# A change to a kernel

A Trainium2 kernel in raw Bass. Each change is traced through the code before it is run; then its result is given, and at the end why.

## The inputs

From the reference program:

~~~python
D_MODEL = 1024
BATCH = 1
SEQ = 512
DEPTH = 1
DEC_BATCH = 8
DEC_SEQ = 8
PAST_LEN = 4096
PAGE_SIZE = 128
EPS = 1e-6
D_FF = ((8 * D_MODEL // 3 + 127) // 128) * 128
GLA_WIDTH = D_MODEL // 2
GLA_HEADS = 4
GLA_DV = GLA_WIDTH // GLA_HEADS
GLA_DK = GLA_DV // 2
GLA_QK_WIDTH = GLA_HEADS * GLA_DK
GLA_GATE_RANK = 16
GLA_TAU = 16.0
GLA_CHUNK = 16
S5_WIDTH = D_MODEL - GLA_WIDTH
S5_P = 16
S5_GROUPS = S5_WIDTH // S5_P
S5_N = 64
S5_DT_MIN = 0.001
S5_DT_MAX = 0.1
MIX_WIDTH = GLA_WIDTH + S5_WIDTH
CROSS_HEADS = 4
CROSS_DH = D_MODEL // CROSS_HEADS
MEM_LEN = 256
IN_SIZES = (GLA_QK_WIDTH, GLA_QK_WIDTH, GLA_WIDTH, GLA_GATE_RANK, GLA_WIDTH, S5_WIDTH)
IN_WIDTH = sum(IN_SIZES)
SPLIT_POINTS = tuple(int(s) for s in np.cumsum(IN_SIZES)[:-1])
kernel_name = "hymba_gla_s5_macaron_decode_step"
~~~

The reference program's inputs, by name, type and shape:

~~~text
x_prompt: float32 [1, 512, 1024]
x_sample: float32 [8, 8, 1024]
state_gla: float32 [1, 8, 4, 64, 128]
state_s5_re: float32 [1, 8, 32, 64]
state_s5_im: float32 [1, 8, 32, 64]
cache_mem_k: float32 [1, 8, 256, 4, 256]
cache_mem_v: float32 [1, 8, 256, 4, 256]
mem_prompt: float32 [1, 256, 1024]
g_ffn1: float32 [1, 1024]
w_ffn1_gu: float32 [1, 1024, 5632]
w_ffn1_down: float32 [1, 2816, 1024]
g_mix: float32 [1, 1024]
w_in: float32 [1, 1024, 2064]
w_gla_gate: float32 [1, 16, 256]
b_gla_gate: float32 [1, 256]
g_gla_out: float32 [1, 128]
s5_lambda_re: float32 [1, 32, 64]
s5_lambda_im: float32 [1, 32, 64]
s5_log_dt: float32 [1, 32]
s5_b_re: float32 [1, 32, 64, 16]
s5_b_im: float32 [1, 32, 64, 16]
s5_c_re: float32 [1, 32, 16, 64]
s5_c_im: float32 [1, 32, 16, 64]
s5_d: float32 [1, 32, 16]
s5_w_glu: float32 [1, 32, 16, 16]
s5_b_glu: float32 [1, 32, 16]
w_out: float32 [1, 1024, 1024]
g_cross: float32 [1, 1024]
g_mem: float32 [1, 1024]
w_cq: float32 [1, 1024, 1024]
w_ckv: float32 [1, 1024, 2048]
w_co: float32 [1, 1024, 1024]
g_ffn2: float32 [1, 1024]
w_ffn2_gu: float32 [1, 1024, 5632]
w_ffn2_down: float32 [1, 2816, 1024]
g_final: float32 [1024]
~~~

## The kernel

This version passes the check below. Parts that the changes do not touch are left out, as marked.

~~~python
import math
from contextlib import ExitStack
import concourse.bass as bass
from concourse import mybir
F32 = mybir.dt.float32
F32R = mybir.dt.float32r
I32 = mybir.dt.int32
ALU = mybir.AluOpType
ACT = mybir.ActivationFunctionType
AX = mybir.AxisListType.X
P = 128
D = 1024
KD = D // P
TP, NB, BT = 512, 8, 8
# ... lines 15 to 18 left out
F = 2816
FT = F // P
# ... lines 21 to 27 left out
G, N5, P5 = 32, 64, 16
L5 = 8
# ... lines 30 to 38 left out
MW = 10752
# ... lines 40 to 42 left out
def hymba_kernel(nc, A, O, consts):
    with ExitStack() as ctx:
# ... lines 45 to 50 left out
        def S(name):
            if name not in sems:
                sems[name] = ctx.enter_context(nc.semaphore(name))
            return sems[name]
# ... lines 55 to 74 left out
        sq = sb("sq", [P, 2, T])
# ... lines 76 to 80 left out
        AR = sb("AR", [P, 16 * T + MW])
        PR = AR[:, 0:16 * T].rearrange("p (f t) -> p f t", t=T)
        MM = AR[:, 16 * T:16 * T + MW]
        def view(base, at, *dims):
            n = 1
            for d in dims:
                n *= d
            v = base[:, at:at + n]
            if len(dims) == 1:
                return v
            names = "abcd"[:len(dims)]
            return v.rearrange(f"p ({' '.join(names)}) -> p {' '.join(names)}",
                               **{k: d for k, d in zip(names[1:], dims[1:])})
        PS = ctx.enter_context(nc.psum_tensor("PS", [P, 8, 512], F32))
        def bank(b, *dims, at=0, rows=P):
            n = 1
            for d in dims:
                n *= d
            v = PS[0:rows, :, :].rearrange("p b n -> p (b n)")[:, b * 512 + at:b * 512 + at + n]
            if len(dims) == 1:
                return v
            names = "abcd"[:len(dims)]
            return v.rearrange(f"p ({' '.join(names)}) -> p {' '.join(names)}",
                               **{k: d for k, d in zip(names[1:], dims[1:])})
        zb = gua[:, 1:3, :]
        QP = view(Hs, 0, 2, T)
        KS = PR[:, 6:8, :]
        TOT = {1: zb, 2: gs.rearrange("p (f n) -> p f n", f=2), 4: view(MM, 10384, 2, T // 4), 8: view(MM, 8896, 2, T // 8),
# ... lines 109 to 128 left out
        CA = view(MM, 0, G, L5 + 1, P5)
        tc = view(MM, 4608, G, C5P)
        sg = view(MM, 6656, G, C5P)
        sm = view(cst, C_SCAN, 15, G)
        x0 = view(MM, 9776, NB, G)
        s1 = view(MM, 10032, NB, G)
# ... lines 135 to 137 left out
        bU, bV, BV, Bb = (view(AR, 512 * i, G, P5) for i in range(4))
        cU, cV = (view(AR, 2048 + 512 * i, G, P5) for i in range(2))
        pr, pi = (view(AR, 3072 + 288 * i, G, L5 + 1) for i in range(2))
        prr, pir = (view(AR, 3648 + 256 * i, G, L5) for i in range(2))
        x0s = view(AR, 4160, NB, G)
        dd = AR[0:P5, 4416:4416 + G]
        prep = AR[:, 4448:5120]
        WT = view(AR, 5120, G, L5, P5)
# ... lines 146 to 197 left out
        A11, A12, S1, S2, S4, A22, S3 = range(7)
# ... lines 199 to 209 left out
        xdiag = sq[:, 0, :]
        xin = view(MM, 0, NT, D)
        row_means, roots, row_tmp = mst[:, 6:6 + NT], mst[:, 12:12 + NT], mst[:, 18:18 + NT]
        groups = []
# ... lines 214 to 220 left out
        def ffn(which):
            f0 = 0
            for i, nf in enumerate(FGROUPS):
                add("gu", A[f"w_ffn{which}_gu"], 2 * nf, KD, 0, (f0 * P, F + f0 * P, P), f0=f0 + (which - 1) * FT,
                    seven=2 * PLAIN.get((which, i), 0))
                add("down", A[f"w_ffn{which}_down"], KD, nf, f0 * P, (0, P, 2 * P),
# ... lines 227 to 232 left out
        add("down", A["w_out"], KD, KD, 0, (0, P, 2 * P), norm=2, half=False)
        add("q", A["w_cq"], KD, KD, 0, (0, P, 2 * P))
        add("down", A["w_co"], KD, KD, 0, (0, P, 2 * P), norm=3, half=False)
# ... lines 236 to 241 left out
        FIRST_UNIT = [0]
# ... lines 243 to 249 left out
        def after(v):
# ... lines 251 to 265 left out
        mm_done = S("mm_done")
        ps_free = S("ps_free")
        sq_ready, acc_ready = S("sq_ready"), S("acc_ready")
        x_hi, x_lo = S("x_hi"), S("x_lo")
        acc_zero = S("acc_zero")
        ss, rt, r_ready = S("ss"), S("rt"), S("r_ready")
        g_scaled, g_act, hid, hid_hi, hid_lo = (S(n) for n in (
            "g_scaled", "g_act", "hid", "hid_hi", "hid_lo"))
        gla_out, s5_out, kv_out = S("gla_out"), S("s5_out"), S("kv_out")
# ... lines 275 to 281 stand in the diff
            return 3 * r if r <= 4 else 12 + 2 * (r - 4)
        block = ctx.enter_context(nc.Block())
        class Mark:
            def __init__(self, eng):
                self.eng, self.n = eng, {}
            def __call__(self, ins, name, by=1):
                ins.then_inc(S(name), by)
                self.n[name] = self.n.get(name, 0) + by
                self.eng.wait_ge(S(name), self.n[name])
# ... lines 291 to 293 left out
        def _(e):
# ... lines 295 to 297 left out
            def parameters(i):
                with nc.allow_non_contiguous_dma(reason="16-column rows of w_in, small parameters"):
                    if i == 1:
# ... lines 301 to 303 left out
                        e.dma_start(sm[:, 0, :], A["s5_log_dt"].broadcast_to([P, G])).then_inc(S("d_s5"), 16)
# ... lines 305 to 356 left out
            for n in range(4, groups[W_O]["n0"] + 4):
# ... lines 358 to 371 left out
                if 0 <= s0 < L5:
                    e.wait_ge(S("tt_zero"), 1)
                    e.wait_ge(S("dve_points"), POINT["ktd_ok"])
                    for s in (s0, s0 + 1):
                        e.dma_start(TT[P5 * s:P5 * s + P5, :, P5 * s:P], Kt[:, :, 0:P - P5 * s]).then_inc(S("tt_in"), 16)
                if n == groups[KV]["n0"] + 5:
# ... lines 378 to 380 left out
                    e.wait_ge(S("dve_points"), POINT["s1o_ok"])
# ... lines 382 to 411 left out
        def _(e):
# ... lines 413 to 417 left out
            def sums(m):
# ... lines 419 to 423 left out
                for k in range(KD - 1 if m == 4 else KD):
# ... lines 425 to 427 left out
                    e.tensor_tensor(acc[:, 0:T], acc[:, 0:T], sq[:, k % 2, :], ALU.add).then_inc(acc_ready, 1)
            mark = Mark(e)
            TTT, TSC = e.tensor_tensor, e.tensor_scalar
            def own(ins):
                mark(ins, "pool_own")
            def point(ins, value):
                ins.then_inc(S("pool_points"), 1)
                e.wait_ge(S("pool_points"), value)
            def mul(o, a, b):
                own(TTT(o, a, b, ALU.mult))
# ... lines 438 to 442 left out
            def exp(o, x, k, pw):
# ... lines 444 to 446 left out
                for part in (LN2_HI, LN2_LO):
                    own(TSC(pw, k, -part, None, ALU.mult))
                    own(TTT(x, x, pw, ALU.add))
                poly(o, x, [1.0 / math.factorial(i) for i in range(8, -1, -1)])
                own(TSC(k, k, 127.0, 8388608.0, ALU.add, ALU.mult))
                own(e.tensor_copy(pw.bitcast(I32), k))
                mul(o, o, pw)
            def times(o_r, o_i, a_r, a_i, b_r, b_i, u, v):
                mul(u, a_r, b_r)
                mul(v, a_i, b_i)
                own(TTT(o_r, u, v, ALU.subtract))
                mul(u, a_r, b_i)
                mul(v, a_i, b_r)
                own(TTT(o_i, u, v, ALU.add))
            def one_col(t, j):
                return t[:, :, j:j + 1].rearrange("p g a -> p (g a)")
            def wide(t, n):
                return t[:, :, None].broadcast_to([P, G, n])
            def s5_chain():
                dt, dr, th, mag, r8, sn, cs, lr, li, t0, t1, t2, fr, fi = (sm[:, i, :] for i in range(14))
                e.wait_ge(S("prep_in"), 4)
# ... lines 468 to 470 left out
                mul(dr, dt, lr)
                mul(th, dt, li)
                own(TSC(t1, th, 1.0 / TWO_PI, None, ALU.mult))
                own(TSC(t1, t1, ROUND, None, ALU.add))
                own(TSC(t1, t1, -ROUND, None, ALU.add))
                for part in (PI_A, PI_B, PI_C):
                    own(TSC(t0, t1, -part, None, ALU.mult))
                    own(TTT(th, th, t0, ALU.add))
                own(TSC(th, th, 0.5, None, ALU.mult))
                exp(mag, dr, t1, t2)
                mul(r8, mag, mag)
                mul(r8, r8, r8)
                mul(r8, r8, r8)
                mul(t0, th, th)
                poly(t1, t0, [(-1.0) ** i / math.factorial(2 * i + 1) for i in range(7, -1, -1)])
                mul(t1, t1, th)
                poly(t2, t0, [(-1.0) ** i / math.factorial(2 * i) for i in range(8, -1, -1)])
                mul(sn, t1, t2)
                own(TSC(sn, sn, 2.0, None, ALU.mult))
                mul(cs, t1, t1)
                own(TSC(cs, cs, -2.0, 1.0, ALU.mult, ALU.add))
            def s5_parameters():
                dt, dr, th, mag, r8, sn, cs, lr, li, t0, t1, t2, fr, fi = (sm[:, i, :] for i in range(14))
                own(e.memset(pr[:, :, 0:1], 1.0))
                own(e.memset(pi[:, :, 0:1], 0.0))
                ar, ai = one_col(pr, 1), one_col(pi, 1)
                mul(ar, mag, cs)
                mul(ai, mag, sn)
                own(TSC(t1, ar, -1.0, None, ALU.add))
                mul(fr, t1, lr)
                mul(t2, ai, li)
                own(TTT(fr, fr, t2, ALU.add))
                mul(fr, fr, sm[:, 14, :])
                mul(fi, ai, lr)
                mul(t2, t1, li)
                own(TTT(fi, fi, t2, ALU.subtract))
                mul(fi, fi, sm[:, 14, :])
                for w in (1, 2, 4):
                    times(pr[:, :, w + 1:2 * w + 1], pi[:, :, w + 1:2 * w + 1], pr[:, :, 1:w + 1], pi[:, :, 1:w + 1],
                          pr[:, :, w:w + 1].broadcast_to([P, G, w]), pi[:, :, w:w + 1].broadcast_to([P, G, w]),
                          view(prep, 0, G, w), view(prep, 256, G, w))
                for d, src in ((prr, pr), (pir, pi)):
                    own(e.tensor_copy(d, src[:, :, 0:L5][:, :, ::-1]))
                e.wait_ge(S("d_s5"), 16 * 12)
                own(TSC(bV[0:64], bV[0:64], -1.0, None, ALU.mult))
                tb = view(prep, 0, G, P5)
                mul(Bb, bU, wide(fr, P5))
                mul(tb, bV, wide(fi, P5))
                own(TTT(Bb, Bb, tb, ALU.add))
# ... lines 520 to 540 stand in the diff
                    times(t0, t1, cs, sn, cs, sn, t2, dr)
                    mul(t2, t0, t0)
                    mul(dr, t1, t1)
                    own(TTT(t2, t2, dr, ALU.add))
# ... lines 545 to 568 stand in the diff
                    e.wait_ge(S("hi_ok"), 4 * v + 1)
                    TTT(operands(v, A11, 2, 1), raw[:, n % 4, :].rearrange("p (s x) -> p s x", s=2),
                        operands(v, A11, 2, 0).bitcast(F32), ALU.subtract).then_inc(S("lo_a"), 1)
                    e.wait_ge(S("hi_ok"), 4 * v + 4)
                    TTT(operand(v, A22, 1), raw[:, (n + 1) % 4, 512:1024].rearrange("p (k n) -> p k n", k=HK),
                        operand(v, A22, 0).bitcast(F32), ALU.subtract).then_inc(S("lo_a"), 1)
            plain_lows(0)
            s5_chain()
            plain_lows(1)
            e.wait_ge(S("pr_done"), 7 * FIRST_FFN2)
# ... lines 579 to 587 stand in the diff
            point(TSC(PR[:, 4:6, :], PR[:, 4:6, :], DK ** -0.5, None, ALU.mult), POINT["q_ok"])
            e.wait_ge(S("cst_in"), 48)
            e.wait_ge(S("u2_ok"), 3)
            e.wait_ge(S("u2_a"), 2)
            point(TTT(keep5, sm[:, 4, :][:, :, None].broadcast_to([P, G, C5P]),
                chunk_keep[:, None, :].broadcast_to([P, G, C5P]), ALU.mult), POINT["keep_ok"])
            e.wait_ge(S("d_ok"), 5)
            e.memset(wglu, 0.0).then_inc(S("tt_zero"), 1)
            e.wait_ge(S("dve_points"), POINT["scan_ok"])
            mark(e.memset(XS[:, :, 0:1], 0.0), "xs_ends")
            mark(e.tensor_copy(XS[:, :, C5P:C5], x0.rearrange("p b g -> p g b")), "xs_ends")
# ... lines 599 to 601 left out
            e.wait_ge(S("pe_points"), POINT["s1_mm"])
# ... lines 603 to 607 left out
            for c in range(4):
                e.tensor_copy(qz[:, :, c::4, BT * c:BT * c + BT],
                              qT[:, :, TP:T].rearrange("p f (b t) -> p f b t", b=NB)[:, :, c::4, :]).then_inc(S("qz_ok"), 1)
            e.wait_ge(S("qz_ok"), 4)
            e.wait_ge(S("s_mm"), 4)
            e.memset(PTz, 0.0).then_inc(S("pool_points"), 1)
# ... lines 614 to 618 left out
        def _(e):
# ... lines 620 to 622 left out
            def dense(n, par, K, xa, xb, width=TH, parts=2, ready=None, inside=None, each=None, ahead=False):
# ... lines 624 to 626 left out
                b0 = 6 if ahead else 2 * par
                last = None
                for i in range(K):
# ... lines 630 to 632 left out
                    for wi, (w, x) in enumerate(((wh, xa), (wh, xb), (wl, xa))):
                        for j in range(parts):
                            last = mm(bank(b0 + j, width), w[:, par, k * P:(k + 1) * P],
# ... lines 636 to 692 left out
            def s5_turn():
                e.wait_ge(S("d_s5"), 16 * 12)
                for j in range(4):
                    last = e.transpose(bank(5, P, at=j * P), nat[:, j, :], ident)
                last.then_inc(S("pe_points"), 1)
                e.wait_ge(S("x0n_in"), 64)
                for j in range(2):
                    e.transpose(bank(6, P, at=j * P), x0n[:, j, :], ident)
# ... lines 701 to 708 stand in the diff
                    for j in range(4):
                        last = e.transpose(bank(4 + r % 2, P, at=j * P), WT[:, 4 * r + j, :, :].rearrange("p s q -> p (s q)"), ident)
                    last.then_inc(S("win_mm"), 1)
                    if r == 1:
                        for i in range(8):
                            for q in range(4):
                                g = 8 * q + i
                                last = mm(PS[32 * q:32 * q + P5, 6 + i // 4, (i % 4) * P:(i % 4 + 1) * P], Bb[:, g, :],
                                          CA[:, g, 0:L5, :].rearrange("p j q -> p (j q)"), skip_group_check=True)
# ... lines 718 to 724 left out
            def unit(v):
                n, first, U = units[v], v in FIRST_UNIT, u_bank(v)
                lo, hi, lo_t, hi_t = slice(0, HK), slice(HK, KD), slice(0, TH), slice(TH, T)
                base = HK if v >= FIRST_FFN2 else 0
                e.wait_ge(S("lo_a"), 2 * v + 1)
                if v == 0:
                    e.wait_ge(S("prep_in"), 4)
# ... lines 732 to 735 left out
                product(v, A11, U, xh[:, lo, lo_t], xl[:, lo, lo_t])
# ... lines 737 to 742 left out
                product(v, S1, 2, tok_h[:, :, 0, :], tok_l[:, :, 0, :])
# ... lines 744 to 746 left out
                product(v, S2, U, tok_h[:, :, 2, :], tok_l[:, :, 2, :], begins=False)
                e.wait_ge(S("e_ok"), 4 * v + 2)
                product(v, S4, 2, xh[:, hi, hi_t], xl[:, hi, hi_t], begins=False)
# ... lines 750 to 753 left out
                product(v, S3, U, tok_h[:, :, 1, :], tok_l[:, :, 1, :], begins=False)
            def seven_group(i, within=None, each=None):
# ... lines 756 to 758 left out
                for b in range(KD):
# ... lines 760 to 763 left out
                    dense(groups[gi]["n0"] + b, b % 2, groups[gi]["K"], yh, yl, ready=(hid_lo, groups[gi - 1]["f0"]) if b == 0 else None,
# ... lines 765 to 780 left out
            dense_group(5, yh, yl, ready=(hid_lo, groups[4]["f0"]))
            s5_matrices()
            def gate_rank(k0):
                if k0 == 0:
                    e.wait_ge(S("dve_points"), POINT["wzg_ok"])
# ... lines 786 to 794 left out
            def turn_u(s):
                if s == 0:
                    e.wait_ge(ps_free, seq(groups[W_IN]["n0"]) + 6)
                    e.wait_ge(S("dve_points"), POINT["zg_ok"])
# ... lines 799 to 803 left out
            def turn_u2(r):
                if r == 0:
                    e.wait_ge(S("ut_ok"), L5 // 2)
                    e.wait_ge(S("ut_v"), L5 // 2)
# ... lines 808 to 830 left out
            def s5_outputs(r):
                if r == 0:
                    e.wait_ge(S("tt_in"), 16 * L5)
# ... lines 834 to 846 left out
            def turn_z(s):
                if s == 0:
                    e.wait_ge(S("dve_points"), POINT["s1_ok"])
# ... lines 850 to 858 left out
            def turn_v(j):
                if j == 0:
                    e.wait_ge(ps_free, seq(groups[W_IN + 1]["n0"]) + 6)
                    e.wait_ge(S("dve_points"), POINT["s1o_ok"])
# ... lines 863 to 872 left out
            def glu(f):
                if f == 0:
                    e.wait_ge(S("zt_ok"), L5 // 2)
                    e.wait_ge(S("zt_a"), L5 // 2)
# ... lines 877 to 924 left out
            def level(r):
                if r == 0:
                    e.wait_ge(S("pool_points"), POINT["q_ok"])
# ... lines 928 to 930 left out
                else:
                    e.wait_ge(S("dve_points"), POINT["qp_ok"])
# ... lines 933 to 990 left out
            def decode_outputs():
# ... lines 992 to 996 left out
                e.wait_ge(S("dve_points"), POINT["qm_ok"])
# ... lines 998 to 1249 left out
        def _(e):
# ... lines 1251 to 1258 left out
            def group(gi, body, hook=None):
                g = groups[gi]
                for i in range(g["n"]):
                    n = g["n0"] + i
                    if hook and i == 0 and gi:
                        hook()
                    if n != 1:
                        conv(n + 2)
                    if n == 0:
                        hook()
                        conv(3)
                    body(i // 2, n, i % 2)
            def norm_in(m, i, par):
# ... lines 1272 to 1274 left out
                if m == 1 and k == 0:
                    e.wait_ge(S("prep_in"), 10)
# ... lines 1277 to 1279 left out
                e.activation(sq[:, par, :], chunk(h, k), ACT.Square).then_inc(sq_ready, 1)
# ... lines 1281 to 1287 left out
            def high_gate(v):
                e.wait_ge(raw_in[units[v] % 4], 16 * (units[v] // 4 + 1))
                if v >= 2:
                    e.wait_ge(S("pr_done"), 7 * v - 11)
                e.activation(operands(v, A11, 2, 0), raw[:, units[v] % 4, :].rearrange("p (s x) -> p s x", s=2),
                             ACT.Copy).then_inc(S("hi_ok"), 1)
            def high_sums(v):
                e.wait_ge(S("sum_ok"), 4 * v + 4)
                if v >= 2:
                    e.wait_ge(S("pr_done"), 7 * v - 9)
                e.activation(operands(v, S1, 3, 0), sums124, ACT.Copy).then_inc(S("hi_ok"), 1)
            def high_last(v):
# ... lines 1300 to 1305 left out
                e.activation(operand(v, S3, 0), sum3, ACT.Copy).then_inc(S("hi_ok"), 1)
# ... lines 1307 to 1322 left out
            def unit(v):
# ... lines 1324 to 1327 left out
                high_gate(after(v)) if after(v) else conv(units[v] + 2)
# ... lines 1329 to 1331 left out
                high_sums(after(v)) if after(v) else conv(units[v] + 3)
# ... lines 1333 to 1342 left out
            def hidden(i, n, par, g):
                if par == 0:
                    e.wait_ge(g_scaled, i + (g["f0"] + 1))
                    e.activation(act[:], gs[:], ACT.Silu).then_inc(g_act, 1)
                else:
                    e.wait_ge(hid, i + (g["f0"] + 1))
                    e.activation(chunk(yh, i), us[:], ACT.Copy).then_inc(hid_hi, 1)
            def second_half_high():
                e.wait_ge(S("kept_ok"), 2)
                for i in range(2):
                    e.activation(xh[:, 2 * i:2 * i + 2, TH:T], kept[i], ACT.Copy).then_inc(S("kept_ok"), 1)
            def seven_group(i):
                for v in range(FIRST_UNIT[i], FIRST_UNIT[i + 1]):
                    unit(v)
                hidden_high(v)
                g = groups[groups.index(seven_groups[i]) + 1]
                for b in range(KD):
# ... lines 1360 to 1367 stand in the diff
                        if b == KD - 1:
                            mark(e.activation(mst[:, 5:6], eps[:], ACT.Sqrt), "act_own")
                        e.wait_ge(ps_free, seq(n) + 3)
                        norm_in(4, b // 2, b % 2)
            def row_squares(j):
                w = min(P, T - j * P)
                mark(e.activation(xsq[0:w, :], xin[0:w, j, :], ACT.Square, accum_out=mst[0:w, j:j + 1]), "xsq_ok")
            def first_norm(m):
                if m:
# ... lines 1377 to 1388 left out
            e.wait_ge(S("prep_in"), 1)
# ... lines 1390 to 1413 left out
            hidden(0, 0, 0, groups[0])
            for k in range(HK):
                tokens_high(k)
            hidden(0, 1, 1, groups[0])
            conv(4)
            tokens_high(4)
            hidden(1, 2, 0, groups[0])
            conv(5)
            tokens_high(5)
            hidden(1, 3, 1, groups[0])
            tokens_high(6)
            high_gate(0)
            hidden(2, 4, 0, groups[0])
            tokens_high(7)
            high_sums(0)
            hidden(2, 5, 1, groups[0])
# ... lines 1430 to 1433 left out
            group(4, lambda i, n, par: hidden(i, n, par, groups[4]))
            def norm1(i, n, par):
                e.wait_ge(ps_free, seq(n) + 3)
                norm_in(1, i, par)
            group(5, norm1)
# ... lines 1439 to 1449 left out
            def swap(half):
                gg = slice(16 * half, 16 * half + 16)
                e.wait_ge(S("dve_points"), POINT["scan_ok"])
                e.activation(zin[0:64, gg, :], zz[64:128, gg, :], ACT.Copy).then_inc(S("swap_a"), 1)
            def gelu(r):
                e.wait_ge(S("y_mm"), r + 1)
                for t in range(2):
                    e.activation(Y2[:, 4 * t:4 * t + 4, 64 * r:64 * r + 64].rearrange("p t (g q) -> p g t q", g=4),
                                 bank(4 + r % 4, 4, L5, P5, rows=C5)[:, :, 4 * t:4 * t + 4, :], ACT.Gelu_apprx_tanh).then_inc(S("y_g"), 1)
            def beside(b):
                if b == 4:
                    e.wait_ge(S("tt_in"), 16 * L5)
                    for s in range(0, L5, 2):
                        e.wait_ge(S("ut_mm"), s + 1)
                        e.activation(UT[:, :, s, :], bank(4 + s % 4, G, P5, rows=C5), ACT.Copy).then_inc(S("ut_ok"), 1)
# ... lines 1465 to 1482 left out
                elif b == 9:
                    e.wait_ge(S("pe_points"), POINT["z_mm"])
# ... lines 1485 to 1490 left out
                elif b in (10, 11):
                    e.wait_ge(S("dve_points"), POINT["s1_ok"])
                    for r in range(4 * b - 40, 4 * b - 36):
                        gelu(r)
                elif b == 12:
                    e.wait_ge(S("y_mm"), 8)
                    e.dma_start(mnat, A["mem_prompt"][0].rearrange("(j p) d -> p j d", p=P)).then_inc(S("mem_in"), 16)
                    for s, tiles, part in ((0, (), ()), (2, (0, 1), ()), (4, (2, 3), (0,)), (6, (4,), (1,))):
                        e.wait_ge(S("zt_mm"), s + 1)
                        e.activation(zT[:, :, s::L5], bank(4, 4, C5), ACT.Copy).then_inc(S("zt_a"), 1)
# ... lines 1501 to 1508 left out
                elif b == 13:
# ... lines 1510 to 1512 left out
                    e.wait_ge(S("dve_points"), POINT["sp_ok"])
# ... lines 1514 to 1522 left out
                elif b == 14:
                    for q in range(KD):
                        e.wait_ge(S("memt_mm"), q + 1)
                        e.activation(mh[:, q, :], bank(4 + q % 4, M), ACT.Copy, scale=gains[:, G_MEM, q:q + 1]).then_inc(S("memx_hi"), 1)
                        if q == 3:
                            e.wait_ge(S("mix_ok"), 4)
                            e.activation(zb, zt, ACT.Exp, scale=1.0 / TAU).then_inc(S("a_ok"), 1)
# ... lines 1530 to 1539 left out
            def gated(i):
# ... lines 1541 to 1557 left out
                elif i == 12:
                    e.wait_ge(S("dve_points"), POINT["oms_ok"])
# ... lines 1560 to 1580 left out
            def norm2(i, n, par):
# ... lines 1582 to 1584 left out
                if k == 4:
                    e.wait_ge(S("snew_ok"), 2 * NB)
# ... lines 1587 to 1691 left out
        def _(e):
            mark = Mark(e)
            TTT, TSC, STT, CP = e.tensor_tensor, e.tensor_scalar, e.scalar_tensor_tensor, e.tensor_copy
            def own(ins):
                mark(ins, "dve_own")
            def point(ins, value):
                ins.then_inc(S("dve_points"), 1)
                e.wait_ge(S("dve_points"), value)
            def conv(n):
# ... lines 1701 to 1704 left out
                TTT(wl[:, n % 2, 0:K * P], raw[:, n % 4, 0:K * P], wh[:, n % 2, 0:K * P].bitcast(F32), ALU.subtract).then_inc(w_lo, 1)
            def group(gi, body, hook=None, after=None):
                g = groups[gi]
                for i in range(g["n"]):
                    n = g["n0"] + i
                    if hook and i == 0:
                        if not gi:
                            conv(2)
                        hook()
                        if gi:
                            conv(n + 2)
                    e.wait_ge(mm_done, seq(n) + 3)
                    body(i // 2, n, i % 2)
                    if n == 0:
                        conv(3)
                    elif not (hook and i == 0) and n != 1:
                        conv(n + 2)
                    if after:
                        after(i // 2, n, i % 2)
# ... lines 1724 to 1727 left out
            def norm_in(m, i, par):
                k = i * 2 + par
                if m < 4:
                    e.wait_ge(x_hi, i * 2 + (8 * m + par + 1))
                    STT(chunk(xl, k), chunk(h, k), gains[:, gain_of[m], bass.ds(k, 1)], chunk(xh, k).bitcast(F32),
                        ALU.mult, ALU.subtract).then_inc(x_lo, 1)
# ... lines 1734 to 1740 left out
            def rms(m):
                if m == 0:
# ... lines 1743 to 1746 left out
                    for j in range(NT):
                        w = min(P, T - j * P)
                        TSC(xdiag[0:w, j * P:j * P + w], ident[0:w, 0:w], roots[0:w, j:j + 1], float(D), ALU.mult, ALU.mult).then_inc(S("xdiag_ok"), 1)
# ... lines 1750 to 1754 left out
            def down(g):
                def body(i, n, par):
                    k = i * 2 + par
                    hk = chunk(h, k)
                    STT(two(hk), halves(2 * par), 0.5 if g["half"] else 1.0, two(hk), ALU.mult, ALU.add).then_inc(ps_free, 1)
                return body
            def normed(g):
                def after(i, n, par):
                    e.wait_ge(ps_free, seq(n) + 3)
                    norm_in(g["norm"], i, par)
                return after if g["norm"] is not None else None
            def down_group(gi, hook=None):
                group(gi, down(groups[gi]), hook=hook, after=normed(groups[gi]))
            def raw_half(n, a):
                return raw[:, n % 4, 512 * a:512 * a + 512]
            def sum_of(j, v):
                g, u = units[v], units[v] + 1
                if j == S1:
                    e.wait_ge(raw_in[g % 4], 16 * (g // 4 + 1))
                    e.wait_ge(raw_in[u % 4], 16 * (u // 4 + 1))
                    if v:
                        e.wait_ge(S("lo_s"), 2 * v - 1)
                    ins = TTT(bank(4, 512), raw_half(u, 0), raw_half(u, 1), ALU.add)
                elif j == S2:
                    e.wait_ge(S("sum_ok"), 4 * v + 1)
                    ins = TTT(bank(5, 512), bank(4, 512), raw_half(g, 0), ALU.add)
                elif j == S3:
                    if v:
                        e.wait_ge(S("lo_s"), 2 * v)
                    ins = TTT(view(MM, 10240, 512), raw_half(g, 0), raw_half(u, 0), ALU.add)
                else:
                    e.wait_ge(S("sum_ok"), 4 * v + 2)
                    ins = TTT(bank(6, 512), bank(5, 512), raw_half(g, 1), ALU.add)
                ins.then_inc(S("sum_ok"), 1)
            def low_sums(v):
                e.wait_ge(S("hi_ok"), 4 * v + 2)
                TTT(operands(v, S1, 3, 1), sums124, operands(v, S1, 3, 0).bitcast(F32), ALU.subtract).then_inc(S("lo_s"), 1)
            def low_last(v):
                e.wait_ge(S("hi_ok"), 4 * v + 3)
                TTT(operand(v, S3, 1), sum3, operand(v, S3, 0).bitcast(F32), ALU.subtract).then_inc(S("lo_s"), 1)
            def tokens_low(k, base=0):
                kk = k % HK
                e.wait_ge(S("t_hi"), base + k + 1)
                if k < HK:
                    TTT(tok_l[:, kk, 0, :], tok_f[:, kk, 0, :], tok_hf[:, kk, 0, :], ALU.subtract).then_inc(S("t1_lo"), 1)
                else:
                    TTT(tok_l[:, kk, 1:4, :], tok_f[:, kk, 1:4, :], tok_hf[:, kk, 1:4, :], ALU.subtract).then_inc(S("t_lo"), 1)
            def token_sums(k, which=G_FFN1):
# ... lines 1803 to 1805 left out
                if k < HK:
                    e.wait_ge(S("xg_ok"), k + (1 if which == G_FFN1 else HK + 1))
                    TTT(tok_f[:, k, 0, :], xg[:, k, 0:TH], xg[:, k, TH:T], ALU.subtract).then_inc(S("t_sum"), 1)
                else:
                    mark(STT(tok_f[:, kk, 1, :], h[:, k, TH:T], gain, xg[:, kk, TH:T], ALU.mult, ALU.subtract), "t_sum")
                    mark(STT(tok_f[:, kk, 2, :], tok_f[:, kk, 1, :], -1.0, xg[:, kk, 0:TH], ALU.mult, ALU.subtract), "t_sum")
                    STT(tok_f[:, kk, 3, :], h[:, k, 0:TH], gain, tok_f[:, kk, 2, :], ALU.mult, ALU.add).then_inc(S("t_sum"), 1)
                    mark.n["t_sum"] += 1
            def finish(v):
                e.wait_ge(S("pr_done"), 7 * v + 7)
                e.wait_ge(S("e_ok"), 4 * v + 4)
                TTT(two(us[:]), two(sq[:, 1, :]), bank(u_bank(v), TH)[:, None, :].broadcast_to([P, 2, TH]), ALU.subtract).then_inc(S("c_ok"), 1)
# ... lines 1818 to 1821 left out
            def hidden_low(v):
# ... lines 1823 to 1825 left out
                TTT(yl[:, f, :], us[:], yh[:, f, :].bitcast(F32), ALU.subtract).then_inc(hid_lo, 1)
            def unit(v):
                nxt, going = after(v), v not in FIRST_UNIT
                if nxt:
                    sum_of(S1, nxt)
                low_last(v)
                if nxt:
                    for j in (S2, S3, S4):
                        sum_of(j, nxt)
# ... lines 1835 to 1838 left out
                low_sums(nxt) if nxt else conv(units[v] + 3)
# ... lines 1840 to 1844 left out
                TTT(two(gs[:]), two(sq[:, 0, :]), halves(1), ALU.add).then_inc(S("c_ok"), 1)
                e.wait_ge(S("c_ok"), 2 * v + 1)
                TTT(gs[:], gs[:], R[:], ALU.mult).then_inc(g_scaled, 1)
            def hidden(i, n, par, g):
                if par == 0:
                    TTT(two(gs[:]), halves(6 if n == 2 else 0), two(R[:]), ALU.mult).then_inc(g_scaled, 1)
                    e.wait_ge(g_scaled, i + (g["f0"] + 1))
                    e.sem_inc(ps_free, 1)
                else:
                    TTT(two(us[:]), halves(2), two(R[:]), ALU.mult).then_inc(ps_free, 1)
                    e.wait_ge(ps_free, seq(n) + 3)
                    e.wait_ge(g_act, i + (g["f0"] + 1))
                    TTT(us[:], us[:], act[:], ALU.mult).then_inc(hid, 1)
            def second_half_low():
                e.wait_ge(S("kept_ok"), 4)
                for i in range(2):
                    TTT(xl[:, 2 * i:2 * i + 2, TH:T], kept[i], xh[:, 2 * i:2 * i + 2, TH:T].bitcast(F32), ALU.subtract).then_inc(S("kept_ok"), 1)
            def plain_low(i, n, par, g):
                if par:
                    e.wait_ge(hid, i + (g["f0"] + 1))
                    e.wait_ge(hid_hi, i + (g["f0"] + 1))
                    TTT(chunk(yl, i), us[:], chunk(yh, i).bitcast(F32), ALU.subtract).then_inc(hid_lo, 1)
            def seven_group(i, within=None):
# ... lines 1868 to 1870 left out
                hidden_low(v)
                g = groups[groups.index(seven_groups[i]) + 1]
                for b in range(KD):
                    n = g["n0"] + b
                    e.wait_ge(mm_done, seq(n) + 3)
                    STT(two(h[:, b, :]), halves(2 * (b % 2)), 0.5, two(h[:, b, :]), ALU.mult, ALU.add).then_inc(ps_free, 1)
                    if n == len(blocks) - 1:
                        e.wait_ge(ps_free, seq(n) + 3)
# ... lines 1879 to 1889 stand in the diff
                        within()
            def parameters_turned():
                e.wait_ge(S("lam_mm"), 2)
                mark(CP(sm[:, 7:9, :], bank(4, 2, G)), "prep_in")
                own(TTT(sm[:, 12:14, :], sm[:, 7:9, :], sm[:, 7:9, :], ALU.mult))
# ... lines 1895 to 1900 stand in the diff
                mark(CP(cU[0:64], cc[0:64]), "prep_in")
                mark(TSC(cU[64:128], cc[64:128], -1.0, None, ALU.mult), "prep_in")
                mark(TSC(cV[0:64], cc[64:128], -1.0, None, ALU.mult), "prep_in")
                mark(TSC(cV[64:128], cc[0:64], -1.0, None, ALU.mult), "prep_in")
                e.wait_ge(S("pe_points"), POINT["x0_mm"])
                mark(CP(x0, bank(6, NB, G)), "prep_in")
                mark(CP(x0s, bank(6, NB, G, at=256)), "prep_in")
            e.sem_inc(w_lo, 2)
            e.sem_inc(mm_done, 2)
            e.sem_inc(ps_free, 2)
            e.wait_ge(S("lam_mm"), 1)
            mark(CP(gains[:, G_FFN1, :], bank(1, KD)), "prep_in")
            for k in range(KD):
# ... lines 1914 to 1917 left out
                STT(xl[:, k, :], h[:, k, :] if k % 2 == 0 else xt, gains[:, G_FFN1, k:k + 1], xh[:, k, :].bitcast(F32),
                    ALU.mult, ALU.subtract).then_inc(x_lo, 1)
# ... lines 1920 to 1927 left out
            for n in range(6):
                e.wait_ge(mm_done, seq(n) + 3)
                hidden(n // 2, n, n % 2, groups[0])
# ... lines 1931 to 1940 left out
                if n == 5:
                    low_sums(0)
                plain_low(n // 2, n, n % 2, groups[0])
                if 0 < n < 5:
                    token_sums(n + 3)
                if n == 3:
                    parameters_turned()
                elif n == 4:
                    for j in (S1, S2, S3, S4):
# ... lines 1950 to 1957 stand in the diff
            e.wait_ge(S("pe_points"), POINT["kt_mm"])
            e.wait_ge(S("win_a"), 4)
            for q in range(4):
                mark(CP(Kt[:, 8 * q:8 * q + 8, :], PS[32 * q:32 * q + P5, 6:8, :].rearrange("p b (i j) -> p (b i) j", j=P)), "s5_v")
            own(TTT(ktmp, ident[0:P5, None, 0:P5].broadcast_to([P5, G, P5]), dd[:, :, None].broadcast_to([P5, G, P5]), ALU.mult))
            point(TTT(Kt[:, :, 0:P5], Kt[:, :, 0:P5], ktmp, ALU.add), POINT["ktd_ok"])
            e.wait_ge(S("wzg_in"), 16)
            point(TTT(wzg, wzg, gains[:, G_MIX, :][:, :, None].broadcast_to([P, KD, RANK]), ALU.mult), POINT["wzg_ok"])
            def proj(f0, scales):
                def body(i, n, par):
                    f = i * 2 + (f0 + par)
                    TTT(two(chunk(PR, f)), halves(2 * par), two(R[:]), ALU.mult).then_inc(ps_free, 1)
# ... lines 1970 to 1972 left out
            def rotate(r):
                n = min(G, 7 * r + 7) - 7 * r
                gg = slice(7 * r, 7 * r + n)
# ... lines 1976 to 1978 left out
                own(TTT(p1, d[:, :, 0:C5P], tc[:, gg, :], ALU.mult))
                own(TTT(p2, dw, sg[:, gg, :], ALU.mult))
                own(TTT(zin[:, gg, :], p1, p2, ALU.add))
                mark(TTT(s1[:, :, gg].rearrange("p b g -> p g b"), d[:, :, C5P:C5], s1[:, :, gg].rearrange("p b g -> p g b"), ALU.add), "d_ok")
            def rotate_back(half):
                gg = slice(16 * half, 16 * half + 16)
                own(CP(zin[64:128, gg], zz[0:64, gg]))
                e.wait_ge(S("swap_a"), half + 1)
                own(TTT(zin[:, gg], zin[:, gg], sg[:, gg], ALU.mult))
                own(TTT(zz[:, gg], zz[:, gg], tc[:, gg], ALU.mult))
                mark(TTT(XS[:, gg, 1:C5P], zz[:, gg, 0:C5P - 1], zin[:, gg, 0:C5P - 1], ALU.subtract), "xs_ok")
# ... lines 1990 to 1994 left out
            def beside(b):
                if b == 3:
                    e.wait_ge(S("cst_in"), 48)
                    e.wait_ge(S("pe_points"), POINT["zg_mm"])
                    point(TTT(two(zg), PS[:, 6:8, 0:TH], two(R[:]), ALU.mult), POINT["zg_ok"])
                elif b == 4:
                    e.wait_ge(S("tt_in"), 16 * L5)
                    for s in range(1, L5, 2):
                        e.wait_ge(S("ut_mm"), s + 1)
                        CP(UT[:, :, s, :], bank(4 + s % 4, G, P5, rows=C5)).then_inc(S("ut_v"), 1)
# ... lines 2005 to 2009 left out
                elif b == 6:
                    e.wait_ge(S("pool_points"), POINT["tables_ok"])
# ... lines 2012 to 2016 left out
                elif b == 8:
                    rotate(4)
                    fl = "p g c -> p (g c)"
                    e.wait_ge(S("pool_points"), POINT["keep_ok"])
                    point(e.tensor_tensor_scan(zz.rearrange(fl), keep5.rearrange(fl), zin.rearrange(fl), 0.0, ALU.mult, ALU.add), POINT["scan_ok"])
                elif b == 9:
                    rotate_back(0)
                elif b == 10:
                    rotate_back(1)
                    own(TTT(sm[:, 14, :], one_col(zz, C5P - 1), one_col(zin, C5P - 1), ALU.subtract))
                    e.sem_inc(S("dve_points"), 1)
                elif b == 11:
                    e.wait_ge(S("ln_ok"), 1)
                    point(STT(zt, zb, 0.0, zt, ALU.min, ALU.subtract), POINT["sp_ok"])
                elif b == 12:
                    e.wait_ge(S("pe_points"), POINT["s1_mm"])
# ... lines 2033 to 2052 left out
                elif b == 14:
                    for k in range(KD):
                        e.wait_ge(S("memx_hi"), k + 1)
                        STT(ml[:, k, :], bank(4 + k % 4, M), gains[:, G_MEM, k:k + 1], mh[:, k, :].bitcast(F32),
                            ALU.mult, ALU.subtract).then_inc(S("memx_lo"), 1)
                        if k == 3:
                            e.wait_ge(S("a_ok"), 1)
                            e.wait_ge(S("pool_points"), POINT["q_ok"])
                            TTT(QP, q, zb, ALU.mult).then_inc(S("dve_points"), 1)
# ... lines 2062 to 2064 left out
            def advance(r):
# ... lines 2066 to 2070 left out
                TTT(to_q, to_q, TOT[hs][:, :, 0:2 * n:2][:, :, :, None].broadcast_to([P, 2, n, hs]), ALU.mult).then_inc(S("lev_g"), 1)
                TTT(to_k, to_k, TOT[hs][:, :, 1:2 * n:2][:, :, :, None].broadcast_to([P, 2, n, hs]), ALU.mult).then_inc(S("lev_g"), 1)
# ... lines 2073 to 2096 left out
            def chunk_states(f):
                e.wait_ge(S("kv_mm"), f + 1)
                for c in range(NCH):
                    part = PS[:, (1 + 2 * (c % 2), 6 + c % 2)[f], (c // 2) * DV:(c // 2 + 1) * DV]
                    if c == 0:
                        ins = CP(Sall[:, f, 1, :], part)
                    else:
                        e.wait_ge(S("st_ok"), NCH * f + c)
                        ins = STT(Sall[:, f, c + 1, :], Sall[:, f, c, :], TOT[64][:, f, c:c + 1], part, ALU.mult, ALU.add)
                    ins.then_inc(S("st_ok"), 1)
# ... lines 2107 to 2121 left out
            def split_mix(m):
                hd = (0, 2, 1, 3)[m]
                e.wait_ge(S("mix_hi"), 5 + m)
                TTT(yl[:, hd, :], og[:, hd, :], yh[:, hd, :].bitcast(F32), ALU.subtract).then_inc(S("mix_ok"), 1)
# ... lines 2126 to 2168 left out
            def sample_states(k):
                e.wait_ge(S("pe_points"), POINT["kvs_mm"])
# ... lines 2171 to 2186 left out
            def proj(f0):
                def body(i, n, par):
                    f = i * 2 + (f0 + par)
                    TTT(two(chunk(PR, f)), halves(2 * par), two(R[:]), ALU.mult).then_inc(ps_free, 1)
# ... lines 2191 to 2202 left out
            def prompt_probs(r):
# ... lines 2204 to 2207 left out
                e.sem_inc(S("p_ok"), 1)
# ... lines 2209 to 2219 left out
            def decode_turned(c):
                e.wait_ge(S("pt_mm"), TURNS["decode"][c])
                e.wait_ge(S("pool_points"), POINT["ptz_zero"])
                for q in range(4):
                    own(CP(PTz[:, :, :, 4 * c + q, BT * q:BT * q + BT], bank(2, 2, H, 4, BT)[:, :, :, q, :]))
                e.sem_inc(S("pt_ok"), 1)
# ... lines 2226 to 2356 left out
~~~

## The check

Each version is built for the chip and then run in the instruction-level simulator with its race detector on. The run must end, and the outputs must be finite and agree with the reference within bounds. A version can fail by a data race, a semaphore race, a deadlock, NaN or inf, wrong values, a read of memory that it has not written, or a refusal by the build. The simulator fills memory that was never written with NaN and refuses most reads of bytes that still belong to an earlier tile.

## Change 1, to the kernel above

~~~diff
--- before.py
+++ after.py
@@ -275,7 +275,7 @@
         y_out = S("y_out")
         POINT = {name: i + 1 for names in (
             ("c_mm", "x0_mm", "kt_mm", "zg_mm", "z_mm", "s1_mm", "kvs_mm"),
-            ("wt_ok", "ca_ok", "tables_ok", "q_ok", "keep_ok", "ptz_zero"),
+            ("bb_ok", "tables_ok", "q_ok", "keep_ok", "ptz_zero"),
             ("ktd_ok", "wzg_ok", "zg_ok", "scan_ok", "s1_ok", "sp_ok", "s1o_ok", "qp_ok", "qm_ok", "oms_ok"))
             for i, name in enumerate(names)}
         def level_count(r):
@@ -520,21 +520,8 @@
                 mul(BV, bV, wide(fr, P5))
                 mul(tb, bU, wide(fi, P5))
                 own(TTT(BV, BV, tb, ALU.subtract))
-                for out, U, V, p_r, p_i, n in ((WT, Bb, BV, prr, pir, L5), (CA, cU, cV, pr, pi, L5 + 1)):
-                    if out is CA:
-                        e.wait_ge(S("prep_in"), 10)
-                    for g in range(0, G, 4):
-                        gg = slice(g, g + 4)
-                        tv = view(AR, 0, 4, n, P5)
-                        def over_j(t):
-                            return t[:, gg, None, :].broadcast_to([P, 4, n, P5])
-                        def over_q(t):
-                            return t[:, gg, :][:, :, :, None].broadcast_to([P, 4, n, P5])
-                        mul(out[:, gg], over_j(U), over_q(p_r))
-                        mul(tv, over_j(V), over_q(p_i))
-                        own(TTT(out[:, gg], out[:, gg], tv, ALU.add))
-                    e.sem_inc(S("pool_points"), 1)
-            def s5_tables(widths, tmp_u, tmp_v):
+                e.sem_inc(S("pool_points"), 1)
+            def s5_tables():
                 dt, dr, th, mag, r8, sn, cs, lr, li, t0, t1, t2, fr, fi = (sm[:, i, :] for i in range(14))
                 a8r, a8i = one_col(pr, 8), one_col(pi, 8)
                 def double():
@@ -545,24 +532,24 @@
                     own(TSC(t2, t2, -0.5, 1.5, ALU.mult, ALU.add))
                     mul(cs, t0, t2)
                     mul(sn, t1, t2)
-                if widths[0] == 1:
-                    t8 = view(prep, 0, NB, G)
-                    mul(s1, x0, a8r[:, None, :].broadcast_to([P, NB, G]))
-                    mul(t8, x0s, a8i[:, None, :].broadcast_to([P, NB, G]))
-                    own(TTT(s1[0:64], s1[0:64], t8[0:64], ALU.subtract))
-                    own(TTT(s1[64:128], s1[64:128], t8[64:128], ALU.add))
-                    for _ in range(3):
-                        double()
-                    own(e.memset(tc[:, :, 0:1], 1.0))
-                    own(e.memset(sg[:, :, 0:1], 0.0))
-                for w in widths:
-                    times(tc[:, :, w:2 * w], sg[:, :, w:2 * w], tc[:, :, 0:w], sg[:, :, 0:w], wide(cs, w), wide(sn, w),
-                          view(tmp_u, 0, G, w), view(tmp_v, 0, G, w))
+                t8 = view(prep, 0, NB, G)
+                mul(s1, x0, a8r[:, None, :].broadcast_to([P, NB, G]))
+                mul(t8, x0s, a8i[:, None, :].broadcast_to([P, NB, G]))
+                own(TTT(s1[0:64], s1[0:64], t8[0:64], ALU.subtract))
+                own(TTT(s1[64:128], s1[64:128], t8[64:128], ALU.add))
+                for _ in range(3):
+                    double()
+                own(e.memset(tc[:, :, 0:1], 1.0))
+                own(e.memset(sg[:, :, 0:1], 0.0))
+                for w in (1, 2, 4, 8, 16, 32):
+                    ng = min(G, 512 // w)
+                    for gg in (slice(g, g + ng) for g in range(0, G, ng)):
+                        times(tc[:, gg, w:2 * w], sg[:, gg, w:2 * w], tc[:, gg, 0:w], sg[:, gg, 0:w], wide(cs, w)[:, gg], wide(sn, w)[:, gg],
+                              view(AR, 0, ng, w), view(AR, 512, ng, w))
                     if w < 32:
                         double()
-                if widths[-1] == 32:
-                    own(TSC(sg[64:128], sg[64:128], -1.0, None, ALU.mult))
-                    e.sem_inc(S("pool_points"), 1)
+                own(TSC(sg[64:128], sg[64:128], -1.0, None, ALU.mult))
+                e.sem_inc(S("pool_points"), 1)
             def plain_lows(i):
                 for v in range(FIRST_UNIT[i], FIRST_UNIT[i + 1]):
                     n = units[v]
@@ -579,9 +566,8 @@
             e.memset(wgate, 0.0).then_inc(s_const, 1)
             s5_parameters()
             e.wait_ge(S("kept_ok"), 6)
+            s5_tables()
             sums(1)
-            e.wait_ge(hid_lo, FT)
-            s5_tables((1, 2, 4, 8, 16, 32), sq.rearrange("p i t -> p (i t)"), zb.rearrange("p i t -> p (i t)"))
             e.wait_ge(mm_done, seq(groups[W_IN]["n0"]) + 2)
             e.memset(TT, 0.0).then_inc(S("tt_zero"), 1)
             e.wait_ge(ps_free, seq(groups[W_IN]["n0"]) + 8)
@@ -701,8 +687,7 @@
                     last = e.transpose(bank(6, P, at=256 + j * P), x0sn[:, j, :], ident)
                 last.then_inc(S("pe_points"), 1)
             def s5_matrices():
-                e.wait_ge(S("pool_points"), POINT["wt_ok"])
-                e.wait_ge(S("pool_points"), POINT["ca_ok"])
+                e.wait_ge(S("s5_mat"), 24)
                 for r in range(8):
                     if r >= 2:
                         e.wait_ge(S(("win_a", "s5_v")[r % 2]), r // 2)
@@ -1360,8 +1345,11 @@
                     n = g["n0"] + b
                     if b < KD - 2 or i in (1, 4):
                         conv(n + 2)
-                    else:
-                        (high_gate, high_sums)[b - KD + 2](v + 1)
+                    if i in (0, 2, 3):
+                        if b == KD - 3:
+                            high_gate(v + 1)
+                        elif b == KD - 2:
+                            high_sums(v + 1)
                     if i == 1 and b == 2:
                         second_half_high()
                     if i == 4:
@@ -1879,11 +1867,12 @@
                         TSC(yy[:, b, :], h[:, b, :], gains[:, G_FINAL, b:b + 1], None, ALU.mult).then_inc(S("yy_v"), 1)
                     if b < KD - 2 or i in (1, 4):
                         conv(n + 2)
-                    elif b == KD - 2:
-                        for j in (S1, S2, S3, S4):
-                            sum_of(j, v + 1)
-                    else:
-                        low_sums(v + 1)
+                    if i in (0, 2, 3):
+                        if b == KD - 3:
+                            for j in (S1, S2, S3, S4):
+                                sum_of(j, v + 1)
+                        elif b == KD - 2:
+                            low_sums(v + 1)
                     if i == 1 and b == 2:
                         second_half_low()
                     if within and b == 4:
@@ -1895,6 +1884,33 @@
                 own(TTT(sm[:, 14, :], sm[:, 12, :], sm[:, 13, :], ALU.add))
                 mark(e.reciprocal(sm[:, 14, :], sm[:, 14, :]), "prep_in")
                 mark(CP(gains[:, 1:, :].rearrange("p i k -> p (i k)"), bank(7, 5 * KD, at=KD)), "prep_in")
+            def matrix_step(o):
+                out, U, V, p_r, p_i, n = ((WT, Bb, BV, prr, pir, L5), (CA, cU, cV, pr, pi, L5 + 1))[o // 12]
+                gg = slice(8 * (o // 3 % 4), 8 * (o // 3 % 4) + 8)
+                tv = bank(4, 8, n, P5)
+                def over_j(t):
+                    return t[:, gg, None, :].broadcast_to([P, 8, n, P5])
+                def over_q(t):
+                    return t[:, gg, :][:, :, :, None].broadcast_to([P, 8, n, P5])
+                if o == 0:
+                    e.wait_ge(S("pool_points"), POINT["bb_ok"])
+                e.wait_ge(S("s5_mat"), o)
+                if o % 3 == 0:
+                    ins = TTT(out[:, gg], over_j(U), over_q(p_r), ALU.mult)
+                elif o % 3 == 1:
+                    ins = TTT(tv, over_j(V), over_q(p_i), ALU.mult)
+                else:
+                    ins = TTT(out[:, gg], out[:, gg], tv, ALU.add)
+                ins.then_inc(S("s5_mat"), 1)
+            def third_group(i, n, par):
+                plain_low(i, n, par, groups[4])
+                matrix_step(3 * i + par)
+                if par:
+                    matrix_step(3 * i + 2)
+            def third_down(i, n, par):
+                normed(groups[5])(i, n, par)
+                if 2 * i + par < 6:
+                    matrix_step(18 + 2 * i + par)
             def s5_turned():
                 e.wait_ge(S("pe_points"), POINT["c_mm"])
                 cc = bank(5, G, P5)
@@ -1950,8 +1966,8 @@
                         sum_of(j, 0)
             seven_group(0)
             seven_group(1, within=s5_turned)
-            group(4, lambda i, n, par: hidden(i, n, par, groups[4]), after=lambda i, n, par: plain_low(i, n, par, groups[4]))
-            down_group(5)
+            group(4, lambda i, n, par: hidden(i, n, par, groups[4]), after=third_group)
+            group(5, down(groups[5]), after=third_down)
             for r in range(1, 8, 2):
                 e.wait_ge(S("win_mm"), r + 1)
                 mark(CP(Win[:, 4 * r:4 * r + 4, :], bank(5, 4, P)), "s5_v")
~~~

### Trace

1. The diff, hunk by hunk.
 - POINT: the pool list drops "wt_ok" and "ca_ok" and gains "bb_ok". Values become bb_ok 1, tables_ok 2, q_ok 3, keep_ok 4, ptz_zero 5.
 - Pool `s5_parameters`: the WT/CA loop, with `e.wait_ge(S("prep_in"), 10)`, goes. One `sem_inc` of pool_points stays.
 - Pool `s5_tables`: no arguments. Doubling is split in groups, with scratch at AR 0 and 512.
 - Pool main: `s5_tables()` moves before `sums(1)`, and `e.wait_ge(hid_lo, FT)` goes.
 - PE `s5_matrices`: waits on s5_mat 24.
 - ACT and DVE `seven_group`: next-unit preparation moves one block earlier, to b=5 and b=6, and no longer excludes `conv`.
 - DVE: new `matrix_step`, `third_group` and `third_down`, with scratch in `bank(4, 8, n, P5)`.

2. Counts on pool_points. Pool increments once after BV (1), once at the end of `s5_tables` (2), then `point(..., q_ok)` at 3, keep_ok at 4, and the PTz memset at 5. These match the new dict. Every increment follows an `own` wait or carries its own instruction, so that accounting closes.

3. The `conv` and preparation arms in `seven_group`. Before: b<6 conv, b=6 `high_gate`, b=7 `high_sums` for i in (0,2,3). Now b=0..5 conv, b=5 also `high_gate(v+1)`, b=6 `high_sums(v+1)`. DVE: b=5 conv plus the four `sum_of`, b=6 `low_sums`. Is a cycle possible?
 `high_gate` waits for raw_in of units[v+1] and pr_done 7(v+1)-11 = 7v-4, already past because unit v is finished. `high_sums` waits for pr_done 7v-2, also past, and for sum_ok 4(v+1)+4, which DVE's four `sum_of` at b=5 raise.
 DVE `sum_of(S1, v+1)` waits raw_in for blocks g and u = g+1, and lo_s 2(v+1)-1 = 2v+1. `low_sums(v)` and `low_last(v)` have both run by then, giving 2v+2. S3 needs 2v+2, which also holds.

4. Raw ring depth in that move. The group's last block is n0+7, so unit v+1 uses blocks n0+8 and n0+9, ring slots n0 mod 4 and n0+1 mod 4. At b=5, `conv(n0+7)` has been issued on both engines. Slot n0 mod 4 was last held by block n0+4, converted at b=2; slot n0+1 mod 4 by n0+5, converted at b=3. The loads for n0+8 and n0+9 can therefore proceed once those conversions are done. The DMA release waits at "lines 305 to 356" are left out, but the converters they would follow are earlier in program order. No cycle is seen.

5. Banks for the earlier sums. `sum_of` writes banks 4, 5 and 6. At b=5 the down group uses `dense` with b0 = 2*par, so banks 0 to 3. `u_bank(v)` is read by `finish(v)`, which ran before the down group. The `ahead` form uses bank 6 and 7; `ahead=True` callers are in left-out lines, though DVE's `hidden` reads bank 6 only at `n == 2`, in group 0. S3 goes to MM 10240. `high_sums` and `low_sums` write the units' operand storage. Does that overlap wh slots used by down blocks n0+6 and n0+7? `operands(v, ...)` is defined in left-out lines 146 to 197 or 199 to 209. A11 for v+1 at b=5 was previously written at b=6, after the mm_done waits of `conv`.
 Unit v+1's seven operands may share the wh/wl area with the plain blocks. `conv(n)` writes `wh[:, n % 2]`, and `high_gate(v)` waits only on raw_in and pr_done. Previously A11 was written by `high_gate` at b=6 with no wait on mm_done besides the pass-through of ACT's own earlier waits. Were A11 in wh slots, the earlier write at b=6 would have relied on the mm_done wait of conv(n0+7), which covers matmuls of n0+5 only, while slot n0+6 was live. So the old code already wrote it while both slots were live, showing that unit operands are separate from wh/wl. The pr_done guards with 7v-11 agree with a two-deep parity of their own.

6. Pool tables moved earlier. `s5_tables` reads x0, x0s, pr, sm. Who orders x0? `mark(CP(x0, bank(6...)), "prep_in")` is in DVE `s5_turned`, formerly covered by Pool's `prep_in` 10 wait, which is removed. Now the guard is `e.wait_ge(S("kept_ok"), 6)`. kept_ok is raised by ACT `second_half_high` (2), DVE `second_half_low` (2) and an earlier pair; `second_half_low` waits for 4 and increments twice, so kept_ok reaches 6 at i=1, b=2. `s5_turned` is `within`, called at b==4 of `seven_group(1, ...)`. It is therefore later on DVE than kept_ok=6.
 Is there another Pool wait between? The printed Pool order is `plain_lows(1)`, `wait pr_done 7*FIRST_FFN2`, the wgate memset, `s5_parameters()`, `kept_ok 6`, `s5_tables()`. `s5_parameters` waits `d_s5` 16*12, a DMA count. Line 579's neighbourhood is inside the hunk, so nothing hides there: the lines after pr_done are the memset, `s5_parameters`, `kept_ok`, `s5_tables`. The hidden lines 468 to 470 in `s5_chain` precede all of this.

7. What would `mul(s1, x0, ...)` meet? x0 is MM 9776..10032 and s1 10032..10288. x0 written by DVE CP with prep_in. Pool waits on no prep_in after `prep_in` 4. So RAW on x0 and x0s is unordered by any printed semaphore. prep_in tally: gains G_FFN1 1, sm 7:9 2, reciprocal 3, gains 4, then cU..cV 8, x0 9, x0s 10. The removed wait of 10 named exactly those. Through time alone, Pool's long `s5_parameters` chain might finish after b=4, but the race detector judges order, not timing.

8. Could a transitive edge exist? `sums(1)` now follows the tables, and its waits cannot help. `d_s5` is raised by DMA queues; the small-parameter DMAs may be issued early, and nothing ties them to b=4 of seven_group(1): PE `s5_turn` itself waits d_s5, and DVE's x0 copy waits on x0_mm after that. So the x0 write follows d_s5, not the reverse. kept_ok 6 is likewise before.

9. The S3 scratch also deserves a check: MM 10240..10752 is `sum3`, and s1 occupies up to 10288. `sum_of(S3)` for the ffn1 units precedes group 3's end; FFN2 units come later. Pool writes s1 after pr_done 7*FIRST_FFN2, so the S3 reads by the last ffn1 unit are past. This closes.

10. AR scratch in the tables: 0..512 and 512..1024 cover bU and bV, dead after the BV step on the same engine with `own` waits; Bb and BV start at 1024 and 1536. For w=1, ng=32 gives 32 elements; w=16, ng=32 gives 512; w=32, ng=16 gives 512. These fit. The PR area overlaps AR, and W_IN projections write it only after `s5_matrices`.

11. `matrix_step`: CA at n=9 needs 8*9*16 = 1152 floats from bank 4, spanning banks 4 to 6. At o%3==1 both inputs are SBUF; at o%3==2 one input is PSUM, which the Trainium skill's PSUM page permits for a VectorE instruction. Steps: group 4 gives i=0..5 → 18 if six pairs, then 6 in `third_down`, so 24. Bank 4 data for WT and CA follow x0's bank-6 copy on DVE. cU reads follow prep_in marks there. `tables` now runs beside DVE steps on pr, read-only both; Pool writes sm's cs and sn, DVE reads only prr, pir, pr, pi. No conflict.

12. Weighing: semaphores count correctly and the new DVE work looks ordered. The removed `prep_in` 10 wait leaves x0 and x0s read by Pool with kept_ok 6 as the only late guard, which DVE raises at b=2, before writing x0 at b=4. The old `hid_lo` FT wait, which also came after b=4, went as well. The forecast is an unordered write and read on x0, reported as a data race; if Pool were actually early, the read could see unwritten bytes, but the order fault comes first.

Verdict before the run: it fails with a data race (chance of passing: 8 in 100).

### Result

The version read memory that it had not written, or went out of bounds.

~~~text
RuntimeError: Attempt to read data for sbuf tensor AR (id: 27) accessed memory that's potentially conflicting with
  - ARr (line 48, 
~~~

## Trying a fix

Steps 6 and 7 found it: `x0`, at `MM` 9776 and so inside AR, is read with `prep_in` unawaited. The refused AR read fits; ARr likely aliases those bytes, though the message is cut after "line 48". Restoring the `prep_in` 10 wait beside that read covers both copies.

~~~diff
--- before.py
+++ after.py
@@ -534,4 +534,5 @@
                     mul(sn, t1, t2)
                 t8 = view(prep, 0, NB, G)
+                e.wait_ge(S("prep_in"), 10)
                 mul(s1, x0, a8r[:, None, :].broadcast_to([P, NB, G]))
                 mul(t8, x0s, a8i[:, None, :].broadcast_to([P, NB, G]))
~~~

The tenth `prep_in` increment belongs to the `x0s` copy, so both copies are complete before Pool reads them. DVE raises it in `s5_turned`, before group 4 and without needing the tables or `sums(1)`, so no cycle appears; `bb_ok` is raised earlier still. The remaining risk is a second fault in the new PSUM scratch, the earlier tables or the earlier unit preparation, parts of which rest on left-out lines. Chance of passing: 84 in 100.

The patched version passed the check.

The pass shows that `prep_in` 10 suffices in this check; the patched version was not run on a chip. It cures the fault and keeps the change's split between Pool and DVE. It also holds back the `double()` calls after it, which need neither copy. The alias with ARr rests on left-out lines. "`bb_ok` is raised earlier still" holds in Pool's program order only; no printed line orders it before DVE's tenth mark.

## Why change 1 failed

A read on one engine of what another engine wrote must be ordered after that write, by a wait on a count raised after it, directly or through a chain of waits; a count raised before the write does not order it. The Trainium skill's architecture page gives the ground: engines run in parallel and synchronize only through semaphores. Before the change, the wait in the WT/CA loop protected these reads, and so did the `hid_lo` wait at FT. On a chip `s1` could be built from stale bytes; how often was not run.

The trace in hindsight. Steps 6 to 8 reached the cause. Step 12 went wrong: it named the early read of unwritten bytes, but set it aside because "the order fault comes first", and so chose a data race. The remark in step 7 that the detector "judges order, not timing" fed this.

The wait on `kept_ok` is met at b == 2, two blocks before the write, so a read ahead of the write was open. The check refuses most reads of bytes that still belong to an earlier tile, and such a read can meet that rule before any race is reported. That pointed to a read of memory that the version has not written, though only a run could show whether `s5_parameters` finished soon enough.

Step 10 also swapped two names: by `bU, bV, BV, Bb`, BV starts at 1024 and Bb at 1536. Its conclusion stands, since the scratch ends at 1024. Step 11's list of what DVE reads left out `Bb`, `BV`, `cU` and `cV`, which the tables do not write.

To carry over. When a block moves to another engine, list the waits deleted with it and check every later read or write on the old engine that they covered. If the remaining wait is met before the producer writes, weigh a read of unwritten or foreign bytes as well as a race report.
